# A change to a kernel

A Trainium2 kernel in Tile. Each change is traced through the code before it is run; then its result is given, and at the end why.

## The inputs

From the reference program:

~~~python
D_MODEL = 1024
BATCH = 1
SEQ = 1024
DEPTH = 2
DEC_BATCH = 1
DEC_SEQ = 256
PAST_LEN = 128
GRID_W = 64
HEAD_DIM = 64
N_Q_HEADS = 8
N_KV_HEADS = 2
Q_PER_KV = N_Q_HEADS // N_KV_HEADS
Q_WIDTH = N_Q_HEADS * HEAD_DIM
KV_WIDTH = N_KV_HEADS * HEAD_DIM
SG_GROUPS = 8
SG_GROUP_DIM = 64
SG_WIDTH = SG_GROUPS * SG_GROUP_DIM
CHUNK = 128
Q_BLOCK = 128
D_FF = 2048
CONV_W = 3
ROPE_THETA = 10000.0
EPS = 1e-6
IN_WIDTH = Q_WIDTH + 2 * KV_WIDTH + 2 * SG_WIDTH + 2 * D_MODEL
kernel_name = "hybrid_gqa_gmlp_convffn_encoder"
_drawn_inputs = setup_inputs
def setup_inputs(seed: int = 0) -> dict:
    key = jax.random.key(seed)
    ks = jax.random.split(key, 20)
    f32 = jnp.float32
    def nrm(k, shape, fan_in):
        return jax.random.normal(k, shape, f32) * (fan_in ** -0.5)
    def gain(k, shape):
        return 1.0 + 0.02 * jax.random.normal(k, shape, f32)
    return {
        "x_prompt": jax.random.normal(ks[0], (BATCH, SEQ, D_MODEL), f32),
        "x_sample": jax.random.normal(ks[1], (DEC_BATCH, DEC_SEQ, D_MODEL), f32),
        "attn_norm_g": gain(ks[2], (DEPTH, D_MODEL)),
        "w_in": nrm(ks[3], (DEPTH, D_MODEL, IN_WIDTH), D_MODEL),
        "q_norm_g": gain(ks[4], (DEPTH, HEAD_DIM)),
        "k_norm_g": gain(ks[5], (DEPTH, HEAD_DIM)),
        "sg_norm_g": gain(ks[6], (DEPTH, SG_WIDTH)),
        "sg_w": nrm(ks[7], (DEPTH, SG_GROUPS, CHUNK, CHUNK), CHUNK),
        "sg_b": gain(ks[8], (DEPTH, SG_GROUPS, CHUNK)),
        "w_branch_a": nrm(ks[9], (DEPTH, Q_WIDTH, D_MODEL), Q_WIDTH),
        "w_branch_b": nrm(ks[10], (DEPTH, SG_WIDTH, D_MODEL), SG_WIDTH),
        "w_mix_out": nrm(ks[11], (DEPTH, D_MODEL, D_MODEL), D_MODEL),
        "ffn_norm_g": gain(ks[12], (DEPTH, D_MODEL)),
        "w_up": nrm(ks[13], (DEPTH, D_MODEL, 2 * D_FF), D_MODEL),
        "conv_w": nrm(ks[14], (DEPTH, CONV_W, 2 * D_FF), CONV_W),
        "conv_b": 0.02 * jax.random.normal(ks[15], (DEPTH, 2 * D_FF), f32),
        "w_down": nrm(ks[16], (DEPTH, D_FF, D_MODEL), D_FF),
        "final_norm_g": gain(ks[17], (D_MODEL,)),
    }
def setup_inputs(seed=0):
    import zlib
    import numpy as np
    out = dict(_drawn_inputs(seed))
    spreads = {}
    factors = {'attn_norm_g': 2.934,
     'q_norm_g': 8.0,
     'k_norm_g': 8.0,
     'sg_norm_g': 5.447,
     'sg_b': 5.84,
     'ffn_norm_g': 2.788,
     'conv_b': 2.707,
     'final_norm_g': 2.871}
    for name, (base, spread) in spreads.items():
        noise = np.random.default_rng([zlib.crc32(name.encode()), seed]).standard_normal(out[name].shape)
        drawn = base * np.exp(spread * noise) if base else spread * noise
        out[name] = __import__('jax').numpy.asarray(drawn.astype(out[name].dtype))
    for name, factor in factors.items():
        out[name] = (out[name] * factor).astype(out[name].dtype)
    return out
~~~

## The kernel

This version passes the check below. Parts that the changes do not touch are left out, as marked.

~~~python
import math
from contextlib import ExitStack
import numpy as np
import concourse.bass as bass
import concourse.tile as tile
from concourse import mybir
from concourse._compat import with_exitstack
from concourse.masks import make_identity
F32 = mybir.dt.float32
F32R = mybir.dt.float32r
AF = mybir.ActivationFunctionType
ALU = mybir.AluOpType
AX = mybir.AxisListType
P = 128
# ... lines 15 to 21 left out
HD = 64
NH = 8
GRID_W = 64
EPS = 1e-6
GO = (0, 512, 1024)
GN = (512, 512, 256)
GORDER = (2, 0, 1)
# ... lines 29 to 35 stand in the diff
class FM:
    def __init__(self, alloc, nk, dt, name):
        self.nk, self.dt, self.name, self.alloc = nk, dt, name, alloc
        self.slots = [None, None, None]
    def per(self, g):
        return min(self.nk, 2 if g < 2 else 4)
    def make(self, g):
        if self.slots[g] is None:
            per = self.per(g)
            self.slots[g] = [
                self.alloc([P, per, GN[g]], self.dt, f"{self.name}_{g}_{i}")
# ... lines 47 to 49 left out
    def slot(self, g, i):
        return self.slots[g][i]
# ... lines 52 to 58 left out
class FMR:
    def __init__(self, hi, lo, per=2):
        self.h, self.l, self.per, self.n = hi, lo, per, per * len(hi)
    def hi(self, k):
        return self.h[k // self.per][:, k % self.per]
    def lo(self, k):
        return self.l[k // self.per][:, k % self.per]
# ... lines 66 to 72 stand in the diff
        t[i] = [self.alloc([P, 2, 512], F32R, f"{self.name}{x}{j}{i}") for j in "hl"]
        return t[i]
# ... lines 75 to 87 stand in the diff
    def smp(self, k):
        return self.s[0][k // 4][:, k % 4], self.s[1][k // 4][:, k % 4]
LEFT = {"A11": (0, 0), "A21": (0, 1), "A12": (1, 0), "A22": (1, 1), "S2": (2, 0), "S3": (2, 1), "S4": (3, 0), "S1": (3, 1)}
@with_exitstack
def encoder_trunk(ctx, tc, xT, wts, sgw, sgb, cvec, qkg, rope, yT):
# ... lines 93 to 95 left out
    spool = ctx.enter_context(tc.tile_pool(name="spool", bufs=48))
# ... lines 97 to 100 left out
    def psum_layout(doubles):
        while psum:
            psum.pop().release()
        if doubles is None:
            return
        for n, bufs in (("p2", doubles), ("p1", 8 - 2 * doubles)):
# ... lines 107 to 112 left out
        return spool.tile(shape, dt, name=name, tag="s")
# ... lines 114 to 117 left out
    def one():
        return psum[-1].tile([P, 512], F32, name="one", tag="one")
# ... lines 120 to 127 left out
    nc.vector.memset(nhalf, -0.5)
    cv = cpool.tile([P, NCV], F32, name="cv")
    plan = []
    for l in range(DEPTH):
# ... lines 132 to 139 stand in the diff
        def __init__(self):
            self.nst = 0
            self.nsp = 0
            self.st = {}
# ... lines 144 to 149 stand in the diff
                    pass
        def fetch_parts(self, parts):
            i = self.nst
            t = spool.tile([P, 1024], F32, name=f"st{i}", tag="s")
# ... lines 154 to 158 left out
                nc.sync.dma_start(out=t[:, c], in_=wts[i][:, c])
                yield
        def presum(self, eng=None):
            kind, r = plan[self.nsp]
# ... lines 163 to 169 stand in the diff
            eng.tensor_tensor(out=a21, in0=a11, in1=a21, op=ALU.subtract)
            eng.tensor_tensor(out=a11, in0=a22, in1=a11, op=ALU.subtract)
            eng.tensor_tensor(out=a12, in0=a12, in1=a11, op=ALU.subtract)
        def split(self, engs, parts=1):
            i = self.nsp
            kind, r = plan[i]
            src = r + (kind in "bd")
            self.fetch(src + 1)
            if kind == "c":
                self.presum()
            st = self.st[src]
            if kind in "pcd":
                self.st.pop(src)
            hi = spool.tile([P, 1024], F32R, name=f"wh{i}", tag="s")
            lo = spool.tile([P, 1024], F32R, name=f"wl{i}", tag="s")
            self.hl[i] = (hi, lo)
            self.nsp += 1
            n = 1024 // parts
            for j in range(parts):
                c = slice(j * n, (j + 1) * n)
                nc.scalar.copy(out=hi[:, c], in_=st[:, c])
                engs[i % len(engs)].tensor_tensor(
                    out=lo[:, c], in0=st[:, c], in1=hi[:, c].bitcast(F32), op=ALU.subtract
                )
                if j == parts - 1:
                    self.fetch(self.nst + self.ahead - len(self.st))
# ... lines 196 to 202 stand in the diff
    W = Weights()
    both = (nc.vector, nc.gpsimd)
    def wk(i, j, n):
        hi, lo = W[i]
        return hi[:, j * n : (j + 1) * n], lo[:, j * n : (j + 1) * n]
    def mm3(out, whi, wlo, mhi, mlo, start, stop, more=False):
        nc.tensor.matmul(out=out, lhsT=whi, rhs=mhi, start=start, stop=False, skip_group_check=more)
        nc.tensor.matmul(out=out, lhsT=whi, rhs=mlo, start=False, stop=False, skip_group_check=more)
        nc.tensor.matmul(out=out, lhsT=wlo, rhs=mhi, start=False, stop=stop, skip_group_check=more)
    def split_hi(out, in_):
        nc.scalar.copy(out=out, in_=in_)
    def split_lo(out, in_, hi, eng):
        eng.tensor_tensor(out=out, in0=in_, in1=hi.bitcast(F32), op=ALU.subtract)
    def rsqrt_small(dst, src, n):
        nc.gpsimd.tensor_tensor(out=dst, in0=src, in1=nhalf[:, :n], op=ALU.pow)
# ... lines 218 to 225 left out
    class Norm:
# ... lines 227 to 240 left out
        def squares(self, g, i, eng=None, later=False):
            n = GN[g]
            eng = eng or nc.gpsimd
            sq = talloc([P, 2, n], F32, f"sq{i}")
            if g < 2:
                src = self.x.slot(g, i)
            else:
                src = self.x.slot(2, i // 2)[:, 2 * (i % 2) : 2 * (i % 2) + 2, :]
            nc.scalar.activation(out=sq, in_=src, func=AF.Square)
            if i == 0:
                self.acc[g] = sq
            def add():
                acc = self.acc[g]
                if i > 0:
                    eng.tensor_tensor(out=acc, in0=acc, in1=sq, op=ALU.add)
                if i == 3:
                    eng.tensor_tensor(out=acc[:, 0], in0=acc[:, 0], in1=acc[:, 1], op=ALU.add)
            if later:
                return add
            add()
        def pair(self, g, i):
            if self.hhi is not None:
                self.parts(g, 2 * i)
                self.parts(g, 2 * i + 1)
            self.squares(g, i)
        def stat(self, g):
            n = GN[g]
            nt = n // P
            acc = self.acc.pop(g)
            ps = one()[:, :n]
            nc.tensor.matmul(out=ps, lhsT=ones, rhs=acc[:, 0], start=True, stop=True)
            own = acc[:, 1].rearrange("p (t n) -> p t n", n=P)
            nc.vector.tensor_tensor(
                out=own, in0=ps.rearrange("p (t n) -> p t n", n=P),
                in1=ident.unsqueeze(1).to_broadcast([P, nt, P]), op=ALU.mult,
            )
            v = smpool.tile([P, 4], F32, name="nv", tag="nv")[:, :nt]
            nc.vector.tensor_reduce(out=v, in_=own, axis=AX.X, op=ALU.add)
            nc.vector.tensor_scalar(
                out=v, in0=v, scalar1=1.0 / D, scalar2=EPS, op0=ALU.mult, op1=ALU.add
            )
            rsqrt_small(rstd_t[:, 4 * g : 4 * g + nt], v, nt)
        def spread(self, g):
            nt = GN[g] // P
            r = rstd_t[:, 4 * g : 4 * g + nt]
            r2 = smpool.tile([P, 2, 4], F32R, name="r2", tag="r2")
            nc.vector.tensor_copy(out=r2[:, 0, :nt], in_=r)
            nc.vector.tensor_tensor(
                out=r2[:, 1, :nt], in0=r, in1=r2[:, 0, :nt].bitcast(F32), op=ALU.subtract
            )
            self.diag[g] = d = talloc([P, 2, nt, P], F32R, "diag")
            for j in range(2):
                nc.vector.tensor_tensor(
                    out=d[:, j], in0=ident.unsqueeze(1).to_broadcast([P, nt, P]),
                    in1=r2[:, j, :nt].bitcast(F32).unsqueeze(2).to_broadcast([P, nt, P]), op=ALU.mult,
                )
        def bcast(self, g):
            n = GN[g]
            ps = one()[:, :n]
# ... lines 300 to 305 left out
            if self.rb is None:
                self.rb = talloc([P, NT], F32, "rstd_b")
            nc.scalar.copy(out=self.rb[:, GO[g] : GO[g] + n], in_=ps)
        def finish(self, g, y):
            n, per = GN[g], self.x.per(g)
            rb = self.rb[:, GO[g] : GO[g] + n]
            def step(k):
# ... lines 313 to 321 left out
                nc.sync.dma_start(
                    out=y[k * P : (k + 2) * P, GO[g] : GO[g] + n].rearrange("(c p) n -> p c n", p=P),
                    in_=self.x.slot(g, k // per)[:, o : o + 2],
                )
            return [lambda k=k: step(k) for k in range(0, 8, 2)]
    def feature_group(ps, g, wb, ahi, alo, nk):
        out = ps[0][:, GO[g] : GO[g] + GN[g]] if g < 2 else ps[1][:, : GN[2]]
        for k in range(nk):
            whi, wlo = wb(k)
            mm3(out, whi, wlo, ahi.ch(g, k), alo.ch(g, k), k == 0, k == nk - 1)
    def feature_chunk(wb, ahi, alo, nk, order=GORDER):
        ps = (two(), one())
# ... lines 334 to 343 left out
    def run(fs):
        for f in fs:
            f()
    def token_rows(ps, t, wi, per, n):
# ... lines 348 to 355 left out
    def move_x(src, dst, xx, g, load, only=None):
# ... lines 357 to 367 left out
    norm = Norm(x, C_ATT, hhi, hlo)
# ... lines 369 to 393 left out
    for l in range(DEPTH):
# ... lines 395 to 491 left out
        def spatial(c, gu):
# ... lines 493 to 513 left out
            for g in range(3):
                hi = ushi.ch(g, c)
                src = gu[:, GO[g] : GO[g] + GN[g]]
                split_hi(hi, src)
                split_lo(uslo.ch(g, c), src, hi, nc.gpsimd)
        for c in range(4):
            wi = wb0 + 4 + c
# ... lines 521 to 700 left out
        class Unit:
# ... lines 702 to 742 left out
            def transposes(self, a):
# ... lines 744 to 754 left out
                for b in range(0, nb, 4):
# ... lines 756 to 762 left out
                    lo = self.pT[b // 4][1][:, :, a * P : (a + 1) * P]
# ... lines 764 to 830 left out
        W.ensure(qi + 2)
        jobs = [KVTile(t) for t in torder] + [QTile(t) for t in torder]
        n = NTILE
        for i, job in enumerate(jobs[:n]):
# ... lines 835 to 840 left out
        W.ensure(qi + 4, both)
        mm = first_queries(jobs[n], jobs[n + 1])
        next(mm)
        jobs[n - 2].tr()
        jobs[n - 1].s2()
        next(mm)
        jobs[n].s1()
        next(mm)
# ... lines 849 to 853 left out
        def do(c, i):
            nonlocal step
            if c == "m":
                if i not in mms:
                    mms[i] = jobs[i].mm()
                next(mms[i])
            elif c in "tu":
                jobs[i - 2].tr()
            elif c == "v":
                jobs[i - 1].tr()
            elif c in "23":
                jobs[i - 1].s2()
            elif c == "1":
                jobs[i].s1()
            elif i >= n + 3:
# ... lines 869 to 878 left out
        for n in range(step, nh):
            attention_step(n)
            if 24 <= n < 40:
                if n % 4 == 0:
                    prep = W.split((nc.gpsimd,), 4)
                next(prep)
# ... lines 885 to 905 left out
        def operand(n, name):
            out = []
            for g in range(2):
                out.append(FMR([salloc([P, 2, 512], F32R, f"{name}h{g}") for _ in range(n // 2)],
                               [salloc([P, 2, 512], F32R, f"{name}l{g}") for _ in range(n // 2)]))
            s2 = [salloc([P, 2, 2, 256], F32R, f"{name}2") for _ in range(n // 2)]
            out.append(FMR([a[:, 0] for a in s2], [a[:, 1] for a in s2]))
            return out
        def put(op, k, buf):
            for g in range(3):
                src = buf[:, GO[g] : GO[g] + GN[g]]
                split_hi(op[g].hi(k), src)
                split_lo(op[g].lo(k), src, op[g].hi(k), nc.gpsimd)
        def merge(c, tile_i, op, k, later, mid=None):
            ps = (two(), one())
            for g in (2, 0, 1):
                if g == 1 and mid is not None:
                    mid()
                feature_group(ps, g, lambda k: wk(tile_i, (c % 2) * 4 + k, P), ohi, olo, 4)
# ... lines 925 to 929 left out
            fs = times(a, ps, a) + [
                lambda: nc.gpsimd.tensor_tensor(out=a, in0=a, in1=b, op=ALU.add),
# ... lines 932 to 935 left out
            else:
                run(fs)
        def accumulate(op, g, oc, wblock, xx):
            ps = one()[:, : GN[g]]
            n = op[g].n
            for k in range(n):
                whi, wlo = wblock(oc, k)
                mm3(ps, whi, wlo, op[g].hi(k), op[g].lo(k), k == 0, k == n - 1)
# ... lines 944 to 955 stand in the diff
            n = op[0].n
            per = 8 // n
            wblock = lambda oc, k: wk(tile_i + oc // per, (oc % per) * n + k, P)
            W.ensure(tile_i + n)
            order = order or ((0, 1, 2) if final else GORDER)
            eng = nc.vector if final else nc.gpsimd
            add = None
            for gi, g in enumerate(order):
                p = order[gi - 1] if gi else None
                for oc in range(8):
                    accumulate(op, g, oc, wblock, xx)
                    if add is not None:
                        add()
                        add = None
                    if hook is not None:
                        hook(gi, g, oc)
                        continue
                    if final and gi and oc == 2:
                        nm.stat(p)
                        nm.spread(p)
                    if final and gi and oc == 3 + gi:
                        nm.bcast(p)
                        deferred.extend(nm.finish(p, yT))
                    if not final and gi == 1 and oc == 4:
                        nm.stat(p)
                    if oc % 2 == 1:
                        if nm.hhi is not None:
                            nm.parts(g, oc - 1)
                            nm.parts(g, oc)
                        if final:
                            add = nm.squares(g, oc // 2, eng, True)
                        elif gi > 0:
                            nm.squares(g, oc // 2, eng)
                    if not final and gi == 0 and oc == 7:
                        for i in range(4):
                            nm.squares(g, i, eng)
                    if not final and gi == 2 and oc == 1:
                        nm.spread(order[0])
                    if gi == 2 and oc % per == per - 1:
                        W.ensure(tile_i + 4 + oc // per + 1, (nc.vector,))
            if final:
                add()
                pop_deferred()
                nm.stat(2)
                flush_deferred()
                nm.spread(2)
                nm.bcast(2)
                run(nm.finish(2, yT))
# ... lines 1004 to 1008 left out
        wi = wb0 + 34
        m0 = operand(2, "m0")
        merge(0, wi, m0, 0, False, mid=last_pv)
        load_gates(1)
        units = heads = None
        merge(1, wi, m0, 1, False)
        W.ensure(wi + 4)
        m1 = operand(2, "m1")
        merge(2, wi + 1, m1, 0, False)
        merge(3, wi + 1, m1, 1, True)
        W.ensure(wi + 5)
        round_mid(m0, wi + 2, x)
        m0 = None
        m2 = operand(4, "m2")
        for c in range(4, 8):
# ... lines 1024 to 1030 stand in the diff
        xs2 = dpool.tile([D, NT], F32, name="xmid")
        def hnorm(g, k):
            xk = x.ch(g, k)
            nc.vector.scalar_tensor_tensor(
# ... lines 1035 to 1037 left out
        def split2(t, src, eng):
            split_hi(t[0], src)
            split_lo(t[1], src, t[0], eng)
        def h_sample(i):
            for k in range(4 * i, 4 * i + 4):
# ... lines 1043 to 1062 stand in the diff
                for out, a, b in (
                    (e[:, 0], o[:, 0], e[:, 0]), (o[:, 0], o[:, 1], o[:, 0]), (o[:, 1], o[:, 1], e[:, 0])
                )
            ]
            return todo if steps else run(todo)
        def sum_t4(e, o, eng):
            eng.tensor_tensor(out=e[:, 1], in0=e[:, 1], in1=o[:, 1], op=ALU.subtract)
        def h_hook(gi, g, oc):
            i = oc // 2
# ... lines 1072 to 1112 stand in the diff
                self.v, self.b0, self.op = v, b0, op
                self.x = self.y = self.z = self.s = None
            def w(self, what, i):
                t, half = LEFT[what]
                hi, lo = W[self.v[t]]
                o = half * 512 + (self.b0 + i) * P
                return hi[:, o : o + P], lo[:, o : o + P]
            def mm(self, out, left, right, more=False):
                for i in range(self.op.np):
                    whi, wlo = self.w(left, i)
                    bhi, blo = self.op.get(right, i)
                    mm3(out, whi, wlo, bhi, blo, not more and i == 0, i == self.op.np - 1, more)
            def first(self):
                self.x, self.y = one(), one()
                for i in range(self.op.np):
                    for out, left, right in ((self.x, "A11", "B11"), (self.y, "A12", "B21")):
                        mm3(out, *self.w(left, i), *self.op.get(right, i), i == 0, i == self.op.np - 1)
            def direct_steps(self):
                self.s = one()
                n = 2 * self.op.np
                for m, ws in enumerate((("A11", "A12"), ("A21", "A22"))):
                    out = self.s[:, 256 * m : 256 * m + 256]
                    for k in range(n):
                        mm3(out, *self.w(ws[k % 2], k // 2), *self.op.smp(k), k == 0, k == n - 1)
                        if k % (n // 2) == n // 2 - 1:
                            yield
            def direct(self):
                for _ in self.direct_steps():
                    pass
            def p6(self):
                self.mm(self.x, "S2", "T2", True)
            def p5(self):
                self.z = one()
                self.mm(self.z, "S1", "T1")
            def p7(self):
                self.mm(self.x, "S3", "T3", True)
            def p4(self):
                self.mm(self.y, "A22", "T4")
            def p3(self):
                self.mm(self.z, "S4", "B22", True)
        final = l == DEPTH - 1
        actd = dpool.tile([DFF, NT], F32, name="actd")
        class Up:
            def __init__(self, j, v):
                self.j, self.p = j, Product(v, 0, hop)
                self.raw = [None, None]
                self.raw_s = None
                self.dst = [None, None]
# ... lines 1161 to 1167 stand in the diff
                        self.raw[m] = salloc([P, S_P], F32, "raw")
                return self.raw[m]
            def part(self, m, half):
                return self.alloc_raw(m)[:, 512 * half : 512 * half + 512]
            def snap(self, m, half):
                nc.scalar.copy(out=self.part(m, half), in_=self.p.x)
            def add(self, m, half, ps, src=None):
                o = self.part(m, half)
                nc.vector.tensor_tensor(out=o, in0=o if src is None else src, in1=ps, op=ALU.add)
            def sample(self):
                if self.raw_s is None:
                    self.raw_s = salloc([P, 2, S_S], F32, "raw_s")
                nc.scalar.copy(out=self.raw_s, in_=self.p.s.rearrange("p (m n) -> p m n", n=S_S))
            def c22(self):
                self.snap(1, 0)
                self.add(1, 1, self.p.z, self.part(1, 0))
            def c21(self):
                self.add(1, 0, self.p.y)
            def c12(self):
                self.add(0, 1, self.p.z)
            def conv(self, m):
                c = self.j + 16 * m
                c0 = C_CW + l * 96 + c
                w0, w1, w2 = (cv[:, c0 + 32 * i : c0 + 32 * i + 1] for i in range(3))
                bias = cv[:, C_CB + l * 32 + c : C_CB + l * 32 + c + 1]
                d = self.dst[m] = talloc([P, NT], F32, "conv")
                r, rs = self.raw[m], self.raw_s[:, m]
                nc.scalar.activation(out=d[:, :S_P], in_=r, func=AF.Identity, scale=w1, bias=bias)
                nc.scalar.activation(out=d[:, S_P:], in_=rs, func=AF.Identity, scale=w1, bias=bias)
                self.tap[m] = (w0, w2)
            def taps(self, m):
                for _ in self.tap_steps(m):
                    pass
            def tap_steps(self, m):
                d, r, rs = self.dst[m], self.raw[m], self.raw_s[:, m]
                self.raw[m] = None
                for src, o, n in ((r, 0, S_P), (rs, S_P, S_S)):
                    for shift, w in ((-1, self.tap[m][0]), (1, self.tap[m][1])):
                        a, b = (1, n) if shift < 0 else (0, n - 1)
                        nc.vector.scalar_tensor_tensor(
                            out=d[:, o + a : o + b], in0=src[:, a + shift : b + shift], scalar=w,
                            in1=d[:, o + a : o + b], op0=ALU.mult, op1=ALU.add,
# ... lines 1210 to 1212 left out
            def gelu(self):
                nc.scalar.activation(out=self.dst[0], in_=self.dst[0], func=AF.Gelu_apprx_tanh)
            def act(self):
                g, v = self.dst
                nc.vector.tensor_tensor(out=v, in0=v, in1=g, op=ALU.mult)
                nc.sync.dma_start(out=actd[self.j * P : (self.j + 1) * P], in_=v)
                self.dst = self.raw_s = None
        class Round:
            def __init__(self, r, alloc):
                self.r, self.alloc = r, alloc
                self.op = SOp(salloc, 2, f"a{r}")
            def load(self):
                rows = slice(4 * self.r * P, (4 * self.r + 4) * P)
                self.e = [self.alloc([P, 2, 512], F32, "ae") for _ in range(2)]
                self.o = [self.alloc([P, 2, 512], F32, "ao") for _ in range(2)]
                self.sm = salloc([P, 4, S_S], F32, "as")
                for i in range(2):
                    for t, o in ((self.e[i], 0), (self.o[i], 512)):
                        rr = slice((4 * self.r + 2 * i) * P, (4 * self.r + 2 * i + 2) * P)
                        nc.sync.dma_start(out=t, in_=actd[rr, o : o + 512].rearrange("(c p) n -> p c n", p=P))
                nc.sync.dma_start(out=self.sm, in_=actd[rows, S_P:].rearrange("(c p) n -> p c n", p=P))
            def sample(self, eng):
                s = self.op.sample()
# ... lines 1236 to 1245 stand in the diff
                for i in range(2):
                    b22(self.o[i], i, self.op, nc.vector)
            def sums(self):
                out = []
                for i in range(2):
                    e, o = self.e[i], self.o[i]
                    out += sums_first(e, o, nc.vector, True)
                    out.append(lambda e=e, o=o: sum_t4(e, o, nc.vector))
                return out
            def direct_steps(self):
                n = f"a{self.r}"
                g = [[[None] * 2, [None] * 2] for _ in range(2)]
# ... lines 1258 to 1274 stand in the diff
        next(d0)
# ... lines 1276 to 1364 stand in the diff
            u.c12()
            prev = u
        x = FM(salloc, 8, F32, "xd")
        for g in (0, 2, 1):
# ... lines 1369 to 1383 stand in the diff
            if fs:
                f = fs.pop(0)
                if f is not None:
                    f()
        for r in range(3):
            rd = rounds[r]
            nx = rounds[r + 1]
            for q in range(2):
                ps = [Product(range(wi, wi + 4), 2 * m, rd.op) for m in range(2)]
                for m, p in enumerate(ps):
                    k = 4 * q + 2 * m
                    p.first()
# ... lines 1396 to 1400 left out
                    if m == 0:
                        W.ensure(wi + 4)
                    if r == 0 and q == 1:
                        if m == 0:
                            prev.act()
                            nx.load()
                W.ensure(wi + 5)
                if r == 0 and q == 0:
                    t0, t1 = prev.tap_steps(0), prev.tap_steps(1)
                    todo += [lambda: prev.conv(0), lambda: next(t0), lambda: next(t0), lambda: next(t0, None),
                             lambda: (prev.gelu(), prev.conv(1)), lambda: next(t1), lambda: next(t1),
                             lambda: next(t1, None)]
                elif q == 0 and r < 2 or q and r == 0:
                    if r:
                        nx.load()
                    todo += [None, None, lambda: nx.pairs("a"), None, lambda: nx.sample(nc.gpsimd), None,
                             lambda: b22(nx.o[0], 0, nx.op, nc.vector), lambda: b22(nx.o[1], 1, nx.op, nc.vector)]
                elif r < 2:
                    todo += nx.sums()
                elif q:
                    nx.load()
                    todo += [None] * 4 + nx.direct_steps()
                for m, p in enumerate(ps):
                    k = 4 * q + 2 * m
                    p.p6()
                    add_x(1, k, p.x)
                    pop(todo)
                    p.p5()
                    p.p7()
# ... lines 1430 to 1432 left out
                    if m == 1:
                        W.ensure(wi + 6)
                        W.presum()
# ... lines 1436 to 1442 left out
                wi += 4
            while todo:
                pop(todo)
            if r == 0:
                run(nx.sums())
# ... lines 1448 to 1450 left out
        last = nx.plain
# ... lines 1452 to 1454 left out
        else:
            hhi = hlo = None
            norm = Norm(x, C_FIN, None, None)
# ... lines 1458 to 1463 stand in the diff
    out = []
    def cols(w, c0, n, ks):
        return w[ks, :, c0 : c0 + n].transpose(1, 0, 2).reshape(P, -1)
# ... lines 1467 to 1472 left out
    def branch(w, c):
        w4 = w.reshape(4, P, D)
        return np.concatenate([cols(w4, (c + j) * P, P, slice(0, 4)) for j in range(2)], axis=1)
# ... lines 1476 to 1499 left out
    def group(w, ks, ms):
        for par in range(2):
# ... lines 1502 to 1504 left out
            out.append(np.concatenate(blocks, axis=1))
# ... lines 1506 to 1514 left out
    return np.stack(out)
def _rope_tables():
    half = HD // 2
    t = np.arange(S_P)
    freq = np.float32(10000.0) ** (-np.arange(0, half, 2).astype(np.float32) / np.float32(half))
    freq = freq.astype(np.float32)
    ar = (t // GRID_W).astype(np.float32)[:, None] * freq[None, :]
    ac = (t % GRID_W).astype(np.float32)[:, None] * freq[None, :]
    cos = np.concatenate([np.cos(ar), np.cos(ar), np.cos(ac), np.cos(ac)], axis=1)
    sin = np.concatenate([-np.sin(ar), np.sin(ar), -np.sin(ac), np.sin(ac)], axis=1)
    tab = np.stack([cos, sin]).astype(np.float32).reshape(2, 8, P, HD)
    return np.ascontiguousarray(tab.transpose(2, 0, 1, 3))
def _layout(i):
    f = {k: np.asarray(v) for k, v in i.items()}
    a = {}
    a["xT"] = np.ascontiguousarray(np.concatenate([f["x_prompt"][0], f["x_sample"][0]], axis=0).T)
    a["wts"] = np.concatenate(
# ... lines 1532 to 1539 left out
    a["sgw"] = np.ascontiguousarray(f["sg_w"].transpose(0, 3, 1, 2)).reshape(DEPTH, P, 8 * P)
    sgb = np.repeat(f["sg_b"].reshape(DEPTH, 4, 2, P), 64, axis=2)
    a["sgb"] = np.ascontiguousarray(sgb.transpose(0, 2, 1, 3))
    def fcol(v):
        return v.reshape(-1, P).T
    a["cvec"] = np.ascontiguousarray(
        np.concatenate(
# ... lines 1547 to 1553 left out
    qkg = np.stack([f["q_norm_g"], f["k_norm_g"]], axis=1)
    swap = qkg.reshape(DEPTH, 2, 2, 2, 16)[:, :, :, ::-1].reshape(DEPTH, 2, HD)
    qkg = np.stack([qkg, swap], axis=2)[:, :, None]
    a["qkg"] = np.ascontiguousarray(np.broadcast_to(qkg, (DEPTH, 2, P, 2, HD)))
# ... lines 1558 to 1560 left out
def kernel(**inputs):
# ... lines 1562 to 1579 left out
    y = np.asarray(r.results[0]["out_0_dram"]).T
    return (
        np.ascontiguousarray(y[:S_P])[None],
        np.ascontiguousarray(y[S_P:])[None],
    )
~~~

## The check

Each version is built for the chip and then run in the instruction-level simulator with its race detector on. The run must end, and the outputs must be finite and agree with the reference within bounds. A version can fail by a data race, a semaphore race, a deadlock, NaN or inf, wrong values, a read of memory that it has not written, or a refusal by the build. The simulator fills memory that was never written with NaN and refuses most reads of bytes that still belong to an earlier tile. Tile gives a tile its slot at its first write; tiles of one tag take their slots in the order in which the code first writes them, while other ready work may be reordered; a deadlock over slots is found when the kernel is built. The race detector takes semaphore waits and drains, with what follows from them, as order. Queue order serves between TensorE's matmuls and transposes, except in the row-tile case below; on another engine it does not order a compute instruction's write after an earlier compute instruction's read, whatever the distance. It also counts as data races, when nothing orders them, two engines on one PSUM bank and 32-partition quadrant, reads included; two matmuls from different row tiles of one tiling mode into one bank and quadrant; and two Pool instructions in which different Q7 cores both read or both write the same 16 partitions, the cores being counted from each operand's start partition. A wait on an engine's compute instruction covers its earlier compute instructions. Most reads of SBUF or PSUM bytes last written under another tensor's name are refused, padding included.

## Change 1, to the kernel above

~~~diff
--- before.py
+++ after.py
@@ -29,7 +29,7 @@
 NTILE = NT // P
 TILES_PER_LAYER = 94
 MIX_TILES = 46
-SPLITS_PER_LAYER = MIX_TILES + 22 * 4 + 4
+SPLITS_PER_LAYER = MIX_TILES + 2 + 21 * 4 + 4
 CQ, CK, CV, CU, CVS, CGA, CGB = 0, 512, 640, 768, 1280, 1792, 2816
 C_ATT, C_FFN, C_FIN, C_SG, C_CW, C_CB = 0, 16, 32, 40, 48, 48 + 192
 NCV = 48 + 192 + 64
@@ -66,7 +66,7 @@
 class SOp:
     def __init__(self, alloc, np, name):
         self.alloc, self.np, self.name = alloc, np, name
-        self.a, self.b, self.c, self.d = ([None] * np for _ in range(4))
+        self.a, self.b, self.c, self.d, self.e = ([None] * np for _ in range(5))
         self.s = None
     def pair(self, x, i):
         t = getattr(self, x)
@@ -75,13 +75,17 @@
     def b22(self, i):
         self.d[i] = self.alloc([P, 2, 512], F32R, f"{self.name}d{i}")
         return self.d[i]
+    def b12(self, i):
+        self.e[i] = self.alloc([P, 2, 512], F32R, f"{self.name}e{i}")
+        return self.e[i]
     def sample(self):
         n = self.np // 2
         self.s = [[self.alloc([P, 4, 256], F32R, f"{self.name}s{j}{i}") for i in range(n)] for j in "hl"]
         return self.s
     def get(self, what, i):
-        if what == "B22":
-            return self.d[i][:, 0], self.d[i][:, 1]
+        if what in ("B22", "B12"):
+            t = (self.d if what == "B22" else self.e)[i]
+            return t[:, 0], t[:, 1]
         t, j = {"B11": ("a", 0), "B21": ("a", 1), "T1": ("b", 0), "T4": ("b", 1), "T3": ("c", 0), "T2": ("c", 1)}[what]
         h, l = getattr(self, t)[i]
         return h[:, j], l[:, j]
@@ -132,8 +136,8 @@
         r0 = l * TILES_PER_LAYER
         plan += [("p", r0 + i) for i in range(MIX_TILES)]
         r1 = r0 + MIX_TILES
-        plan += [(c, r1 + 2 * j) for j, c in zip((0, 0, 1, 1, 0, 0, 1, 1), "ababcdcd")]
-        for j in range(2, 22):
+        plan += [("p", r1), ("p", r1 + 1)]
+        for j in range(1, 22):
             plan += [(c, r1 + 2 * j) for c in "abcd"]
         plan += [("p", r0 + TILES_PER_LAYER - 4 + i) for i in range(4)]
     class Weights:
@@ -144,6 +148,7 @@
             self.hl = {}
             self.summed = None
             self.ahead = 3
+            self.engs = (nc.gpsimd,)
         def fetch(self, upto):
             while self.nst < min(upto, DEPTH * TILES_PER_LAYER):
                 for _ in self.fetch_parts(1):
@@ -163,7 +168,7 @@
             if kind != "c" or self.summed == r:
                 return
             self.summed = r
-            eng = eng or nc.gpsimd
+            eng = eng or nc.vector
             ta, tb = self.st[r], self.st[r + 1]
             a11, a21, a12, a22 = ta[:, :512], ta[:, 512:], tb[:, :512], tb[:, 512:]
             eng.tensor_tensor(out=a22, in0=a21, in1=a22, op=ALU.add)
@@ -196,7 +201,7 @@
                 yield
         def ensure(self, upto, engs=None):
             while self.nsp < min(upto, len(plan)):
-                for _ in self.split(engs or (nc.gpsimd,)):
+                for _ in self.split(engs or self.engs):
                     pass
         def __getitem__(self, i):
             return self.hl[i]
@@ -944,12 +949,14 @@
             dst = xx.ch(g, oc)
             nc.vector.tensor_tensor(out=dst, in0=dst, in1=ps, op=ALU.add)
             pop_deferred()
-        def round_mid(op, tile_i, xx):
+        def round_mid(op, tile_i, xx, upto=None):
             wblock = lambda oc, k: wk(tile_i + oc // 4, (oc % 4) * 2 + k, P)
             for oc in range(8):
                 for g in range(3):
                     accumulate(op, g, oc, wblock, xx)
-                if oc % 4 == 3:
+                if upto is not None:
+                    W.ensure(upto + oc)
+                elif oc % 4 == 3:
                     W.ensure(tile_i + oc // 4 + 4)
             flush_deferred()
         def round_last(op, tile_i, xx, nm, final=False, hook=None, order=None):
@@ -1024,7 +1031,7 @@
             merge(c, wi + 4 + (c - 4) // 2, m2, c - 4, c == 7)
             if c % 2 == 1:
                 W.ensure(wi + 8 + (c - 4) // 2)
-        round_mid(m1, wi + 6, x)
+        round_mid(m1, wi + 6, x, wi + 9)
         kG = vG = qT = m1 = None
         norm = Norm(x, C_FFN + 8 * l, None, None)
         hop = SOp(salloc, 4, "h")
@@ -1043,20 +1050,17 @@
                 hnorm(2, k)
             if i == 0:
                 hop.sample()
-            split2((hop.s[0][i], hop.s[1][i]), x.slot(2, i), nc.gpsimd)
+            split2((hop.s[0][i], hop.s[1][i]), x.slot(2, i), nc.vector)
         def h_pair(g, i):
             for k in (2 * i, 2 * i + 1):
                 hnorm(g, k)
-        def split_both(t, src, dve=0):
+        def split_both(t, src, eng):
             split_hi(t[0], src)
-            return [
-                lambda j=j, e=e: split_lo(t[1][:, j], src[:, j], t[0][:, j], e)
-                for j, e in ((dve, nc.vector), (1 - dve, nc.gpsimd))
-            ]
-        def b22(o, i, op, eng):
-            d = op.b22(i)
-            split_hi(d[:, 0], o[:, 1])
-            split_lo(d[:, 1], o[:, 1], d[:, 0], eng)
+            return lambda: split_lo(t[1], src, t[0], eng)
+        def b22(o, i, op, eng, j=1):
+            d = op.b22(i) if j else op.b12(i)
+            split_hi(d[:, 0], o[:, j])
+            split_lo(d[:, 1], o[:, j], d[:, 0], eng)
         def sums_first(e, o, eng, steps=False):
             todo = [
                 lambda out=out, a=a, b=b: eng.tensor_tensor(out=out, in0=a, in1=b, op=ALU.subtract)
@@ -1072,41 +1076,39 @@
             if oc % 2 == 1 and not (g == 2 and oc % 4 == 1):
                 move_x(None, xs2, x, g, False, only=i if g < 2 else oc // 4)
             if oc % 2 == 1:
-                norm.squares(g, i, nc.gpsimd if gi == 2 and oc < 4 else nc.vector)
+                norm.squares(g, i, nc.vector)
             if gi == 0:
-                if oc % 2 == 1:
-                    W.ensure(wi + 13 + i)
+                if oc == 1:
+                    W.ensure(v0 + 4)
+                elif oc == 3:
+                    W.presum()
+                elif oc in (5, 7):
+                    W.ensure(v0 + 5 + (oc - 5) // 2)
             elif gi == 1:
                 if oc == 2:
                     norm.stat(1)
                 elif oc == 3:
                     norm.spread(1)
-                    W.presum()
                 elif oc == 5:
                     norm.bcast(1)
-                    W.ensure(wi + 17)
                 elif oc > 5:
                     h_pair(1, oc - 6)
             else:
                 if oc == 0:
-                    norm.stat(2)
                     h_pair(1, 2)
                 elif oc == 1:
-                    norm.spread(2)
+                    norm.stat(2)
                     h_pair(1, 3)
                 elif oc == 2:
+                    norm.spread(2)
+                elif oc == 3:
                     norm.bcast(2)
                     h_sample(0)
-                elif oc == 3:
+                elif oc == 4:
                     h_sample(1)
-                elif oc < 6:
-                    for q in (2 * oc - 8, 2 * oc - 7):
-                        b22(x.slot(1, q), q, hop, nc.gpsimd)
-                    if oc == 5:
-                        W.ensure(wi + 18)
-        W.ahead = 4
+        v0 = wi + 12
+        W.engs = (nc.vector,)
         round_last(m2, wi + 8, x, norm, hook=h_hook, order=(1, 2, 0))
-        wi += 12
         m2 = ohi = olo = None
         class Product:
             def __init__(self, v, b0, op):
@@ -1161,7 +1163,7 @@
                 self.tap = [None, None]
             def alloc_raw(self, m):
                 if self.raw[m] is None:
-                    if self.j == 0:
+                    if self.j < 2:
                         t = talloc([P, NT], F32, "raw")
                         self.raw[m] = t[:, :S_P]
                     else:
@@ -1236,10 +1238,9 @@
                 split2((s[0][0], s[1][0]), self.sm, eng)
                 self.sm = None
             def pairs(self, x):
-                los = []
-                for i in range(2):
-                    los += split_both(self.op.pair(x, i), (self.o if x == "c" else self.e)[i], 1 if x == "c" else 0)
-                run(los)
+                run([
+                    split_both(self.op.pair(x, i), (self.o if x == "c" else self.e)[i], nc.vector) for i in range(2)
+                ])
             def early(self):
                 self.pairs("a")
                 self.sample(nc.vector)
@@ -1258,17 +1259,24 @@
                 def step(h, i):
                     t = [salloc([P, 2, 512], F32R, f"{n}{j}{h}{i}") for j in "hl"]
                     g[h][0][i], g[h][1][i] = t
-                    run(split_both(t, (self.e, self.o)[h][i]))
+                    split2(t, (self.e, self.o)[h][i], nc.vector)
                 def smp():
                     self.sample(nc.gpsimd)
                     self.plain = [FMR(*g[0]), FMR(*g[1]), FMR(self.op.s[0], self.op.s[1], 4)]
                 return [smp] + [lambda h=h, i=i: step(h, i) for h in range(2) for i in range(2)]
-        v0 = wi
         psum_layout(0)
-        def group_tiles(j):
-            return [v0 + i for i in ((0, 1, 4, 5), (2, 3, 6, 7))[j]] if j < 2 else [v0 + 4 * j + i for i in range(4)]
-        ups = [Up(j, group_tiles(j)) for j in range(2)]
-        d0, d1 = (u.p.direct_steps() for u in ups)
+        W.ahead = 4
+        plain, u = Up(0, (v0, v0 + 1)), Up(1, range(v0 + 2, v0 + 6))
+        def block(m, half):
+            p = one()
+            for i in range(4):
+                for k, (left, right) in enumerate(((f"A{m + 1}1", f"B1{half + 1}"), (f"A{m + 1}2", f"B2{half + 1}"))):
+                    mm3(p, *plain.p.w(left, i), *hop.get(right, i), not i and not k, i == 3 and k == 1)
+            nc.scalar.copy(out=plain.part(m, half), in_=p)
+        for i in range(4):
+            for j in (0, 1):
+                b22(x.slot(1, i), i, hop, nc.vector, j)
+        d0, d1 = plain.p.direct_steps(), u.p.direct_steps()
         next(d0)
         next(d0)
         norm.stat(0)
@@ -1276,89 +1284,90 @@
         next(d0)
         norm.spread(0)
         next(d1)
+        next(d1)
         norm.bcast(0)
+        block(0, 1)
+        block(1, 1)
         for _ in d1:
             pass
         los = []
         for i in range(4):
             h_pair(0, i)
             run(los)
-            los = split_both(hop.pair("a", i), x.slot(0, i))
+            los = [split_both(hop.pair("a", i), x.slot(0, i), nc.vector)]
         run(los)
-        for u in ups:
-            u.p.first()
+        block(0, 0)
+        block(1, 0)
+        hop.e = None
+        u.p.first()
         los = []
         for i in range(4):
-            sums_first(x.slot(0, i), x.slot(1, i), nc.vector)
-            sum_t4(x.slot(0, i), x.slot(1, i), nc.gpsimd)
+            e, o = x.slot(0, i), x.slot(1, i)
+            sums_first(e, o, nc.vector)
+            sum_t4(e, o, nc.vector)
             run(los)
-            los = split_both(hop.pair("c", i), x.slot(1, i), 1)
-            if i == 1:
-                ups[0].snap(0, 0)
+            h, lo = hop.pair("c", i)
+            for j in (1, 0):
+                split_hi(h[:, j], o[:, j])
+            los = [lambda o=o, h=h, lo=lo: split_lo(lo[:, 1], o[:, 1], h[:, 1], nc.vector)]
         run(los)
-        ups[0].p.p6()
+        plain.sample()
+        u.sample()
+        u.snap(0, 0)
+        u.p.p6()
+        u.snap(0, 1)
         for i in range(4):
-            if i == 2:
-                ups[0].snap(0, 1)
-            e = x.slot(0, i)
+            h, lo = hop.c[i]
+            split_lo(lo[:, 0], x.slot(1, i)[:, 0], h[:, 0], nc.vector)
+        for i in range(4):
             h, lo = hop.pair("b", i)
-            for j, eng in ((0, nc.vector), (1, nc.gpsimd)):
-                split_hi(h[:, j], e[:, j])
-                split_lo(lo[:, j], e[:, j], h[:, j], eng)
-        for u in ups:
-            u.sample()
-        ups[1].snap(0, 0)
-        W.presum(nc.vector)
-        W.ensure(v0 + 7)
+            split_hi(h, x.slot(0, i))
+            split_lo(lo[:, 0], x.slot(0, i)[:, 0], h[:, 0], nc.vector)
+        u.add(0, 0, u.p.y)
+        for i in range(4):
+            h, lo = hop.b[i]
+            split_lo(lo[:, 1], x.slot(0, i)[:, 1], h[:, 1], nc.vector)
         x = None
-        for u in ups:
-            u.add(0, 0, u.p.y)
-        prev = None
+        prev = plain
         rounds = [Round(r, salloc if r == 0 else talloc) for r in range(4)]
-        for j in range(16):
-            v = v0 + 4 * j
-            if j < 2:
-                u = ups[j]
-            else:
-                u = Up(j, group_tiles(j))
+        for j in range(1, 16):
+            v = v0 + 4 * j - 2
+            if j > 1:
+                u = Up(j, range(v, v + 4))
+                W.ensure(v + 4)
                 u.p.first()
                 u.p.direct()
-            if j == 1:
+            else:
+                u.p.p5()
+                u.p.p7()
+                u.c22()
+                W.ensure(v + 6)
+                W.presum()
+            prev.conv(0)
+            prev.conv(1)
+            if j > 1:
+                u.snap(0, 0)
+            prev.taps(0)
+            prev.gelu()
+            if j > 1:
+                u.add(0, 0, u.p.y)
+            prev.taps(1)
+            prev.act()
+            if j > 1:
+                u.sample()
+            W.ensure(v + 5)
+            if j == 15:
+                rounds[0].load()
+            if j > 1:
                 u.p.p6()
                 u.snap(0, 1)
                 u.p.p5()
                 u.p.p7()
                 u.c22()
                 W.ensure(v + 6)
+                if j == 15:
+                    rounds[0].early()
                 W.presum()
-            if j > 0:
-                prev.conv(0)
-                prev.conv(1)
-                if j > 1:
-                    u.snap(0, 0)
-                    W.ensure(v + 4)
-                prev.taps(0)
-                prev.gelu()
-                if j > 1:
-                    u.add(0, 0, u.p.y)
-                prev.taps(1)
-                prev.act()
-                if j > 1:
-                    u.sample()
-                W.ensure(v + 5)
-            if j == 15:
-                rounds[0].load()
-            if j > 1:
-                u.p.p6()
-                u.snap(0, 1)
-            if j != 1:
-                u.p.p5()
-                u.p.p7()
-                u.c22()
-            W.ensure(v + (8 if j == 0 else 6))
-            if j == 15:
-                rounds[0].early()
-            W.presum()
             u.p.p4()
             u.c21()
             u.p.p3()
@@ -1369,15 +1378,16 @@
             x.make(g)
             move_x(xs2, None, x, g, True)
         run(rounds[0].sums())
-        W.ensure(v0 + 67)
+        W.ensure(v0 + 65)
         rounds[0].pairs("c")
-        W.ensure(v0 + 68)
+        W.ensure(v0 + 66)
         rounds[0].pairs("b")
         hop = None
         def add_x(g, k, ps):
             dst = x.ch(g, k)
             nc.vector.tensor_tensor(out=dst, in0=dst, in1=ps, op=ALU.add)
-        wi = v0 + 64
+        wi = v0 + 62
+        W.engs = both
         last = None
         todo = []
         def pop(fs):
@@ -1458,6 +1468,7 @@
         rounds = rd = nx = None
         round_last(last, wi, x, norm, final)
         psum_layout(None if final else 2)
+        W.engs, W.ahead = (nc.gpsimd,), 3
         last = None
 def _pack_weights(w_in, wa, wb, wm, wu, wd):
     w_in = w_in.reshape(8, P, -1)
~~~

### Trace

1. Diff, in order.
- `SPLITS_PER_LAYER` becomes 46 + 2 + 84 + 4.
- `SOp` gains list `e`, `b12` and "B12": up to four more "s" tiles.
- `plan`: two "p" splits replace the first abcd group, and group 1 loses the mixed order.
- `Weights.engs` is new; `presum` defaults to Vector.
- `round_mid` gets `upto`.
- `split_both` returns one closure; `b22` gets `j`.
- `h_hook` is retimed, with `v0 = wi + 12`.
- `alloc_raw` uses `talloc` for j < 2.
- Up 0 becomes `plain`, computed by `block`; the loop runs j = 1..15.
- Round indices shift from 64 to 62; `W.engs` and `W.ahead` are reset at layer end.

2. Plan count. 46 "p", 2 "p", 21 groups of four and 4 "p" make 136, the constant. Source rows: r1, r1+1, then r1+2j and r1+2j+1 up to r1+43, then r0+90..93, which is 94 rows. Closed.

3. Does `split` keep the right staged tiles? "p" reads st[r] and pops it. Split v0+2 is "a" with r = r1+2 and keeps its tile. v0+3 is "b" with src r1+3, also kept. v0+4 is "c": `self.summed == r` or presum, then pop; v0+5 is "d", pop. The hook's `W.presum()` at oc 3 runs with nsp = v0+4, because `round_mid(m1, wi + 6, x, wi + 9)` ends at `ensure(wi + 16)` = v0+4. It therefore meets kind "c". Both tiles are staged, since "b" did `fetch(src + 1)`.

4. Is `block` the right product? `LEFT` gives A11/A21 in tile v0 and A12/A22 in v0+1, both raw. For m = 0, half = 1: A11·B12 + A12·B22, with B12 = `x.slot(1,i)[:,0]` and B22 = `[:,1]`, written by the two `b22` calls before it. For half 0, B11 and B21 come from pair "a", whose deferred lows are finished by `run(los)`. start is true only at i = k = 0, stop at i = 3, k = 1: 24 matmuls in one bank. `part(m, half)` takes columns 0 or 512 up. `hop.e = None` follows the last B12 read. Values agree.

5. Generators. `direct_steps` has eight k per m and yields at k = 3 and 7, so four yields. d0 gets four `next` calls, enough for all its matmuls; d1 gets two and then the loop. Each mm3 reads `hop.smp`, written by `h_sample(0)` at oc 3 and `h_sample(1)` at oc 4, after `bcast(2)` at oc 3. `stat(2)` at oc 1 follows all four squares of g = 2 in gi 1. Closed.

6. Up 1 sequence. first gives x = A11B11 and y. `snap(0,0)`, p6 adds S2T2, `snap(0,1)`, `add(0,0,y)`, then p5, p7, c22, and p4 restarts y after that read. p6 needs T2 = c[:,1]: high written in the (1,0) loop, low by the deferred closure and the final `run(los)`. T3 low comes next, before p7. T1 and T4 lows are written before p5 and p4. Every half read is written first.

7. PSUM after `psum_layout(0)`: eight "one" banks. Held: plain.s, u.s, u.x, u.y, later u.z, with one or two transients. At most seven. Tile orders Scalar and Vector reads of a bank against TensorE writes.

8. Does "s" overflow 48? Mid `round_mid`, oc = 6: m1 5, m2 10, x 10, tile wi+7 2, wi+8..wi+14 14, staged 3: 44. At pair "a": x0 and x1 8, v0..v0+5 12, s 4, d 4, e 4, a 8, staged 3: 43. At pair "b": x0 4, weights 8, s 4, d 4, a 8, c 8, b 8, raw_s 2, staged 3: 49. That exceeds 48.

9. Correction to step 8: tile v0+2 holds A11 and A21, last used by `u.p.first()` and by d1, both earlier. Live weights are 6, so the total is 47. After x0 goes, j = 1 `ensure(v + 6)` adds four slots with p7 having ended v0+4: 32 hop + 4 + 4 + raw_s 2 + staged 4 = 46.

10. Middle trip j = 3: `ensure(v + 4)` now precedes `first`. hop 32, weights 8, staged 4, prev.raw 2, prev.raw_s 1 = 47; `u.snap(0,0)` makes 48. That just fits. `taps` and `act` then free three. Then u.raw_s, a new weight pair and raw[1] arrive, while v and v+2 die: 47. At j = 15 the load adds 5, but hop.a and hop.s (12) ended at the last `first` and `direct`. Closed.

11. `talloc`: raw for both plain and Up 1 now use it. Order of first writes: plain.raw 2, u.raw 2, then conv dst 0 and dst 1. Does dst 1 need a sixth slot? With five, `conv(1)` waits on Scalar while `taps(0)` on Vector depends on dst 0 and raw only, and its end frees a raw slot. With four, dst 0 itself would wait on tiles that end after it, a cycle. The line with that pool's bufs is left out, so this stays a risk and not a finding. rstd_b ends with the last `h_pair(0,3)`, before u.raw.

12. Engines. The moved operations (among them `sum_t4`, `presum`, `split_lo`) are SBUF to SBUF on Vector, all legal; `rsqrt_small` stays on Pool. Their full-partition operands start in one quadrant. The Trainium skill warns that a Vector read after a Vector write needs a semaphore; Tile tracks these accesses and emits the waits.

13. Later indices. j = 15 uses v0+58..v0+61, so rounds begin at v0+62, matching `wi`. `ensure(v0 + 65)` and `ensure(v0 + 66)` follow. Six groups of four reach v0+86, then four "p", the layer's end at 46 + 90 = 136. `SOp`'s list `e` exists in Rounds but goes unused there.

14. Weighing. No printed line gives a wrong value, an unordered access or an unwritten read. The tightest proved place is 48 of 48 at `u.snap(0,0)`, closed by the ends of the earlier weights. The remaining danger is a slot deadlock in the `talloc` pool if it has four buffers. The forecast is a pass, with deadlock next.

Verdict before the run: it passes the check (chance of passing: 66 in 100).

### Result

The version passed the check.

## Why change 1 passed

A near version deadlocked:

~~~text
DeadlockException: Deadlock detected!
Tile hbl2_8643 (needed by I-8645, InstTensorTensor from kernel.py::220) is waiting for a slot of tag 's' of pool 'spool' (bufs=48); all of that tag's slots are held by hah0_8479, hah1_8485, hah2_8491, hah3_8497, hal0_8480, hal1_8486, hal2_8492, hal3_8498, hbh0_8634, hbh1_8638, hbh2_8642, hbl0_8635, hbl1_8639, hch0_8583, hch1_8592, hch2_8601, hch3_8610, hcl0_8584, hcl1_8593, hcl2_8602, hcl3_8611, hd0_8287, hd1_8293, hd2_8299, hd3_8305, hsh0_8201, hsh1_8202, hsl0_8203, hsl1_8204, raw_s_8615, raw_s_8617, st50_7762, st51_7924, st52_7963, wh49_7816, wh50_7920, wh51_7959, wl49_7817, wl50_7921, wl51_ [cut]
[cut]
~~~

From that version to this one:

~~~diff
--- before.py
+++ after.py
@@ -1318,12 +1318,14 @@
         u.snap(0, 1)
         for i in range(4):
+            h, lo = hop.c[i]
+            split_lo(lo[:, 0], x.slot(1, i)[:, 0], h[:, 0], nc.vector)
+        for i in range(4):
             h, lo = hop.pair("b", i)
             split_hi(h, x.slot(0, i))
             split_lo(lo[:, 0], x.slot(0, i)[:, 0], h[:, 0], nc.vector)
         u.add(0, 0, u.p.y)
-        for t, j, src in ((hop.c, 0, 1), (hop.b, 1, 0)):
-            for i in range(4):
-                h, lo = t[i]
-                split_lo(lo[:, j], x.slot(src, i)[:, j], h[:, j], nc.vector)
+        for i in range(4):
+            h, lo = hop.b[i]
+            split_lo(lo[:, 1], x.slot(0, i)[:, 1], h[:, 1], nc.vector)
         x = None
         prev = plain
~~~

The place that decides is the run of first writes of `hop.pair("b", i)` in tag "s", 48 slots. Before it are held a 8, c 8, `hd` 4, `hs` 4, `raw_s` 2, staged 3 and three weight pairs 6: 35. The four tiles of `x.slot(0, i)` make 39, and eight b tiles make 47.

That sum needs `x.slot(1, i)` to be finished. Its last reader is `split_lo(lo[:, 0], x.slot(1, i)[:, 0], h[:, 0], nc.vector)` over `hop.c`, and this version writes it before the b loop.

The near version wrote those four reads after the b loop. Then 35 + 8 = 43, five b tiles fill 48, and the sixth, `hbl2`, finds no slot. The message agrees: `hbl2_8643` waits, with `hbh0` to `hbh2`, `hbl0`, `hbl1` holding slots and weights 49 to 51 live. It prints 40 holders, the cut `wl51_` included; the missing eight are likely the x tiles.

The rule comes from the message: a tile waits for a slot of its tag until a holder ends. Why the ready c reads were not moved ahead of the waiting write the message does not say; likely they stood behind it on Vector.

On a chip. No chip run of this version is shown, and a pass in the simulator leaves that open.

The trace in hindsight. Step 9 decided it: 47 with six weight tiles, which the message's `wh49` to `wh51` and three staged tiles confirm. Step 8's "weights 8" is false for that moment: six, as step 9 corrects. Neither step says why only x0 is counted at the b loop, though the order of the `hop.c` lows makes it so; step 6 treats that line only as readiness for p7. Step 14 places the risk at `u.snap(0,0)` and the `talloc` pool, not at the b loop, where one slot is spare. Step 10's 48 at `u.snap(0,0)`, which step 14 repeats, is false: tile v, with A11 and A21, is last read by `u.p.first()` and `u.p.direct()`, both written before that snap, so the weights there are 6 and the sum is 46. Step 11 rests on a left-out bufs line; the pass settles that no deadlock arises there in the build. No second fault was asserted.

To carry over. When reordering reads around a loop that first-writes tiles of a nearly full tag, in code whose engines issue their instructions in the order written, count the slots at each first write and check that the last read of each dying tile does not stand behind it on the same engine.
